# Multi-layer transformer forward pass with several kinds of attention

A Trainium2 kernel in raw Bass, and a series of changes to it. Each change is traced through the code, then its result is given.

The program builds one instruction queue per engine in Python and emits the queues in a single block. The matmuls of `lin_block` take activations split into a high and a low float32r part, and weight blocks are taken in the order of `plan`. An ordering between engines is a token, a semaphore with a count, which a later instruction waits for; `Ring` objects keep such tokens per SBUF buffer, and `bf` keeps them per PSUM bank. Generators in `side` hold small work, such as norms, that `tick` steps between the matmuls of `lin_block`. SBUF areas after `DYN` are laid out again for each phase, with `barrier` between phases.

## The inputs

The reference program's inputs, by name, type and shape:

~~~text
x: float32 [1, 512, 1024]
mem: float32 [1, 256, 1024]
mix_norm_g: float32 [2, 1024]
xattn_norm_g: float32 [2, 1024]
ff_norm_g: float32 [2, 1024]
w_mem_q: float32 [2, 1024, 1024]
mem_q_g: float32 [2, 256]
w_mem_o: float32 [2, 1024, 1024]
w_ff1: float32 [2, 1024, 4096]
w_ff2: float32 [2, 4096, 1024]
mem_tok_norm_g: float32 [1024]
w_mem_kv: float32 [1024, 2048]
mem_k_g: float32 [256]
w_in_e: float32 [1, 1024, 928]
pool_w: float32 [1, 4, 128, 128]
pool_scale: float32 [1, 512]
q_lora_g: float32 [1, 256]
w_uq: float32 [1, 256, 768]
kv_lora_g: float32 [1, 128]
w_ukv: float32 [1, 128, 1024]
mla_q_g: float32 [1, 96]
mla_k_g: float32 [1, 96]
w_out_e: float32 [1, 1024, 1024]
w_qkv_o: float32 [1, 1024, 3072]
na_q_g: float32 [1, 64]
na_k_g: float32 [1, 64]
na_rpb: float32 [1, 16, 15, 31]
w_out_o: float32 [1, 1024, 1024]
c_2: float32 [1, 1024]
ctx_2: float32 [1, 256, 1024]
c_ctx_2: float32 [1024]
ada_w_2: float32 [2, 1024, 6144]
ada_b_2: float32 [2, 6144]
norm1_g_2: float32 [2, 1024]
w_in_2: float32 [2, 1024, 3616]
ret_decay_2: float32 [2, 2, 4]
gla_gate_up_2: float32 [2, 2, 16, 256]
gla_gate_b_2: float32 [2, 2, 256]
gla_norm_g_2: float32 [2, 128]
w_out_2: float32 [2, 1024, 1024]
norm2_g_2: float32 [2, 1024]
w_mlp1_2: float32 [2, 1024, 4096]
w_mlp2_2: float32 [2, 4096, 1024]
final_g_2: float32 [1024]
~~~

## The kernel

This version passes the check below. Parts that the changes do not touch are left out, as marked.

~~~python
from contextlib import ExitStack
import concourse.bass as bass
import numpy as np
from concourse import mybir
F = mybir.dt.float32
R = mybir.dt.float32r
ALU = mybir.AluOpType
ACT = mybir.ActivationFunctionType
AX = mybir.AxisListType.X
EPS = 1e-6
S, C, D = 512, 256, 1024
NEG = -1.0e30
XR = 1408
XOFF = 640
VECS = [("mix_g0", 8), ("mix_g1", 8), ("xat_g0", 8), ("xat_g1", 8), ("ff_g0", 8), ("ff_g1", 8),
        ("mq_g0", 2), ("mq_g1", 2), ("mt_g", 8), ("mk_g", 2), ("pool_s", 4), ("ql_g", 2), ("kvl_g", 1),
        ("mlaq_g", 1), ("mlak_g", 1), ("naq_g", 1), ("nak_g", 1), ("n1_g0", 8), ("n1_g1", 8),
        ("n2_g0", 8), ("n2_g1", 8), ("gla_g0", 1), ("gla_g1", 1), ("fin_g", 8), ("decay", 16),
        ("ada_b0", 48), ("ada_b1", 48), ("cvec", 16)]
VOFF, VN = {}, 0
for _n, _w in VECS:
    VOFF[_n] = VN
    VN += _w
CSTS = [("ident", 128), ("ones", 128), ("blk64", 128), ("perm2d", 128), ("perm96", 128),
        ("LE", 128), ("GE", 128), ("GT", 128), ("LT", 128), ("namask", 64)]
COFF, CN = {}, 0
# ... lines 27 to 29 left out
class Engine:
    def __init__(self, sem):
        self.sem, self.n, self.queue, self.seen = sem, 0, [], {}
    def wait(self, *tokens):
        for t in tokens:
            if t is None:
                continue
            if isinstance(t, list):
                self.wait(*t)
                continue
            sem, value = t
            if self.seen.get(id(sem), 0) < value:
                self.seen[id(sem)] = value
                self.queue.append((None, sem, value))
    def __call__(self, fn, *tokens, inc=True):
# ... lines 45 to 49 left out
        return None
    def last(self):
        return (self.sem, self.n)
    def emit(self, eng):
        for fn, sem, value in self.queue:
            if fn is None:
                eng.wait_ge(sem, value)
            else:
                ins = fn(eng)
                if sem is not None:
                    ins.then_inc(sem, value)
class Loader(Engine):
    def __init__(self):
        super().__init__(None)
        self.count = {}
    def load(self, sem, dst, src, *tokens):
        self.wait(*tokens)
        self.queue.append((lambda e, d=dst, s=src: e.dma_start(d, s), sem, 16))
        self.count[id(sem)] = self.count.get(id(sem), 0) + 16
        return (sem, self.count[id(sem)])
class Ring:
    def __init__(self, bufs):
        self.bufs, self.free, self.i = bufs, [[] for _ in bufs], -1
    def next(self):
        self.i = (self.i + 1) % len(self.bufs)
        return self.i, self.bufs[self.i], self.free[self.i]
def rows(ap):
    return ap.rearrange("(k p) n -> p k n", p=128)
def program(nc, A, out):
    ctx = ExitStack()
    def sem(name):
        return ctx.enter_context(nc.semaphore(name))
    s_pe, s_act, s_dve = sem("s_pe"), sem("s_act"), sem("s_dve")
    s_stg = [sem("s_stg0"), sem("s_stg1")]
    s_out = sem("s_out")
    s_bias = [sem("s_bias0"), sem("s_bias1")]
    s_bounce = sem("s_bounce")
    s_ada = [sem("s_ada0"), sem("s_ada1")]
    pe, act, dve = Engine(s_pe), Engine(s_act), Engine(s_dve)
    sp, pl = Loader(), Loader()
    at = [16512]
    end = 229344
    names = [0]
    def place(shape, dt=F, offset=None):
        names[0] += 1
        n = int(np.prod(shape[1:])) * 4
        if offset is None:
            offset, at[0] = at[0], at[0] + (n + 31) // 32 * 32
        assert offset + n <= end, (shape, offset, n, end)
        return nc.alloc_sbuf_tensor_at(f"t{names[0]}", shape, dt, offset=offset)
# ... lines 100 to 106 left out
    X = place([128, 8, S])
    Y = place([128, 4096])
    CX = Y[:, 0:2048].rearrange("p (k t) -> p k t", k=8)
    memK = Y[:, 0:2048].rearrange("p (k t) -> p k t", k=8)
    memV = Y[:, 2048:4096].rearrange("p (i n) -> p i n", i=2)
    STG = [place([128, 2048]) for _ in range(2)]
    HL = [place([128, 2, 2048], R) for _ in range(2)]
    CST = place([128, CN])
    VEC = place([128, VN])
    MOD = [place([128, 48, 2]) for _ in range(2)]
    GM = place([128, 4, 8])
    SC = place([128, 16, 2])
    SIL = place([128, 8, 2])
    LG = place([128, 48])
    SQ = Ring([place([128, S]) for _ in range(2)])
    RS = Ring([place([128, S]) for _ in range(2)])
    TMP = Ring([place([128, S]) for _ in range(2)])
    ST4 = Ring([place([128, 4]) for _ in range(8)])
    EP = place([128, 1])
    DYN = at[0]
    HRoff = DYN
    HR = place([128, 2, 8, S + C], R, DYN)
    D1 = DYN + 2 * 8 * (S + C) * 4
    D1S = DYN + 2 * 8 * S * 4
    P = [ctx.enter_context(nc.psum_tensor(f"ps{i}", [128, 512], F)) for i in range(8)]
    bf = [[] for _ in range(8)]
    def cst(name, rows_=128, cols=None):
        o = COFF[name]
        w = dict(CSTS)[name] if cols is None else cols
        return CST[0:rows_, o:o + w]
    def vec(name, i=0, n=1, rows_=128):
        o = VOFF[name] + i
        return VEC[0:rows_, o:o + n]
    cur = {"HR": HR}
    def barrier(*engines):
        every = [e.last() for e in (pe, act, dve) if e.n]
        for e in engines or (pe, act, dve, sp, pl):
            e.wait(*every)
    misc = {}
    groups = [0]
    def load(dst, src, *tokens, s=None, new=False):
        if new:
            groups[0] += 1
            misc["group"] = sem(f"s_load{groups[0]}")
        return sp.load(misc["group"] if s is None else s, dst, src, *tokens)
    plan = []
    def p_cols(name, w, c0s):
        for c0 in c0s:
            plan.append((rows(w)[:, :, c0:c0 + 256], 8, 256))
# ... lines 156 to 159 left out
        def f1(j):
            one([(rows(w1)[:, :, 512 * j + 256 * b:512 * j + 256 * b + 256], 8, 256) for b in range(2)])
        def f2(j):
            one([(rows(w2)[:, 4 * j:4 * j + 4, 512 * b:512 * b + 512], 4, 512) for b in range(2)])
        f1(0)
        for j in range(8):
            if j < 7:
                f1(j + 1)
            f2(j)
    q4 = [0, 256, 512, 768]
    p_cols("kv", A["w_mem_kv"], range(0, 2048, 256))
    for l in range(2):
        if l == 0:
            p_cols("in", A["w_in_e"][0], [672, 512, 0, 256])
            p_cols("out", A["w_out_e"][0], q4)
        else:
            p_cols("qkv", A["w_qkv_o"][0], range(0, 3072, 256))
            p_cols("out", A["w_out_o"][0], q4)
        p_cols("mq", A["w_mem_q"][l], q4)
        p_cols("mo", A["w_mem_o"][l], q4)
        p_ff(A["w_ff1"][l], A["w_ff2"][l])
    for l in range(2):
        p_cols("ret", A["w_in_2"][l], range(0, 2048, 256))
        p_cols("gla", A["w_in_2"][l], [2048, 2304, 2560, 2816, 3072, 3328, 3360])
        p_cols("out", A["w_out_2"][l], q4)
        p_ff(A["w_mlp1_2"][l], A["w_mlp2_2"][l])
    class Stream:
# ... lines 187 to 230 left out
    W = Stream()
# ... lines 232 to 235 left out
    def a_fn(o, i, f, *tokens, **kw):
        return act(lambda e: e.activation(o, i, f, **kw), *tokens)
    def exp_ln_tables():
        act.queue.append((lambda e: e.preload_act_table_set("natural_log_exp_and_others"), None, 0))
    def d_tt(o, a, b, op, *tokens):
        return dve(lambda e: e.tensor_tensor(o, a, b, op), *tokens)
    def d_ts(o, a, s1, s2, op0, op1, *tokens):
        return dve(lambda e: e.tensor_scalar(o, a, s1, s2, op0, op1), *tokens) if op1 is not None else \
            dve(lambda e: e.tensor_scalar(o, a, s1, None, op0), *tokens)
# ... lines 245 to 249 left out
        t = a_fn(hi, src, ACT.Copy, *tokens)
        u = d_tt(lo, src, hi.bitcast(F), ALU.subtract, t, *tokens)
        return [t, u]
    def rstds_begin(items, inv_n, rows_):
        res = []
        for ss, t in items:
            i, buf, free = RS.next()
            res.append([ss, i, buf[0:rows_, 0:ss.shape[-1]], t, free])
        for x in res:
            x[3] = a_fn(x[2], x[0], ACT.Ln, x[3], x[4], misc["eps"], bias=EP[0:rows_, 0:1], scale=inv_n)
        for x in res:
            x[4] = d_ts(x[0], x[0], inv_n, EPS, ALU.mult, ALU.add, x[3])
        for x in res:
            x[3] = [x[4], a_fn(x[2], x[2], ACT.Exp, x[3], scale=-0.5)]
        return res
    def rstds_end(res):
        for x in res:
            x[3] = d_stt(x[0], x[2], -0.5, x[0], ALU.mult, ALU.mult, x[3])
            x[3] = d_tt(x[0], x[0], x[2], ALU.mult, x[3])
            x[3] = d_stt(x[2], x[0], 1.5, x[2], ALU.add, ALU.mult, x[3])
        return [(i, o, t, t) for (_, i, o, t, _) in res]
    def rstds(items, inv_n, rows_):
        return rstds_end(rstds_begin(items, inv_n, rows_))
    def rstd(ss, n, inv_n, rows_, tss):
        return rstds([(ss, tss)], inv_n, rows_)[0]
    def sumsq(srcs, ones_, bank, off, n, rows_, tokens):
        o = P[bank][0:rows_, off:off + n]
        for j, s_ in enumerate(srcs):
            i, sq, free = SQ.next()
# ... lines 279 to 283 left out
    def norm_to_hr(streams, tx, outs=None):
        hr = cur["HR"]
        th = [[] for _ in range(8)]
        rs, sums = [], []
        for x, (src, n, t0, gain, shift, ss) in enumerate(streams):
            if ss is None:
                bk = 6 + x
                o, t = sumsq([src[:, k, :] for k in range(8)], cst("ones"), bk, 0, n, 128, tx)
            else:
                bk, o, t = ss
            sums.append((bk, o, t))
        for (bk, _, _), (i, r, t1, t3) in zip(sums, rstds([(o, t) for _, o, t in sums], 1.0 / D, 128)):
            bf[bk] = [t1]
            rs.append((i, r, t3))
        rest = None
        for k in range(8):
            for (src, n, t0, gain, shift, _), (i, r, t3) in zip(streams, rs):
                if outs is not None:
                    th[k].append(d_stt(outs[:, k, :], src[:, k, :], gain(k), r, ALU.mult, ALU.mult, t3))
                    continue
                j, tb, free = TMP.next()
                v = tb[:, 0:n]
                hi, lo = hr[:, 0, k, t0:t0 + n], hr[:, 1, k, t0:t0 + n]
                t = d_stt(v, src[:, k, :], gain(k), r, ALU.mult, ALU.mult, t3, free, tx)
                if shift is None:
                    u = a_fn(hi, v, ACT.Copy, t)
                else:
                    u = a_fn(hi, v, ACT.Identity, t, bias=shift(k))
                if rest is not None:
                    rest()
                def rest(v=v, hi=hi, lo=lo, u=u, j=j, k=k, sh=None if shift is None else shift(k)):
                    if sh is None:
                        w = d_tt(lo, v, hi.bitcast(F), ALU.subtract, u)
                    else:
                        w = d_stt(lo, v, sh, hi.bitcast(F), ALU.add, ALU.subtract, u)
                    TMP.free[j] = [u, w]
                    th[k] += [u, w]
        if rest is not None:
            rest()
        for (i, r, t3) in rs:
            RS.free[i] = [dve.last()]
        return th
# ... lines 326 to 339 left out
    def taken(seg):
        flush_gathered()
        k, t = gathered.pop(seg)
        assert k == 8
        return 6 + seg, P[6 + seg][:, 0:(S, C)[seg]], t
    side = []
    def tick():
        while side:
            try:
                next(side[0])
                return
            except StopIteration:
                side.pop(0)
    def finish_side(g=None):
        while side and (g is None or g in side):
            tick()
    def later(g):
        side.append(g)
        return g
    setno = [0]
    def lin_block(xr, kcs, segs, evac, ncols, th, tiles=None, m0=0, keep=False):
        wv, tw = W.held or W.take()
        if keep:
            W.held = (wv, tw)
        tiles = list(range(ncols // 128)) if tiles is None else tiles
        kc = len(kcs)
        pairs = [tiles[i:i + 2] for i in range(0, len(tiles), 2)]
        held = []
        for pr in pairs:
            base = 3 * setno[0]
            setno[0] ^= 1
            both_views = []
            for mi, m in enumerate(pr):
                c0 = m[0] if isinstance(m, tuple) else 128 * m
                views = []
                for (t0, n) in segs:
                    if n == 512:
                        views.append((P[base + mi][:, :], t0, n, base + mi))
                    else:
                        views.append((P[base + 2][:, 256 * mi:256 * mi + 256], t0, n, base + 2))
                both_views.append((mi, m, c0, views))
            ends = {}
            for kk in range(kc):
                pe.wait(th[kcs[kk]])
                for (mi, m, c0, views) in both_views:
                    for (a, b) in ((0, 0), (0, 1), (1, 0)):
                        first, last = kk == 0 and (a, b) == (0, 0), kk == kc - 1 and (a, b) == (1, 0)
                        for vi, (pv, t0, n, bk) in enumerate(views):
                            opens = first and (n == 512 or mi == 0)
                            t = mm(pv, wv[a][:, kk, c0:c0 + 128], xr[:, b, kcs[kk], t0:t0 + n], opens, last,
                                   tw if first else None, bf[bk] if opens else None,
                                   inc=last and vi == len(views) - 1)
                    if last:
                        ends[mi] = t
                if kk in (kc // 2 - 1, kc - 1):
                    tick()
            for (mi, m, c0, views) in both_views:
                held.append((m, views, ends[mi]))
            lastt = t
            if pr is pairs[-1] and not keep:
                W.give(lastt)
            flush_gathered()
            cf = []
            for (m, views, t) in held:
                if len(segs) > 1 or segs[0][1] != 512:
                    t = lastt
                reads = evac(m0 + m if not isinstance(m, tuple) else m[1],
                             [(pv, t0, n) for (pv, t0, n, bk) in views], t)
                for (pv, t0, n, bk), rt in zip(views, reads):
                    if n == 512:
                        bf[bk] = [rt]
                    else:
                        cf.append((bk, rt))
            for bk in {b for b, _ in cf}:
                bf[bk] = [rt for b, rt in cf if b == bk]
            held = []
    def lin_tok(toks, evac, th, cb):
# ... lines 417 to 421 left out
        for ti, i in enumerate(toks):
# ... lines 423 to 425 left out
            for kk in range(8):
                pe.wait(th[kk])
                for (a, b) in ((0, 0), (0, 1), (1, 0)):
                    lastk = kk == 7 and (a, b) == (1, 0)
# ... lines 430 to 445 left out
    tog = [0]
    def cp(o, i, *tokens, scale=None, who=None):
        tog[0] ^= 1
        if tog[0] if who is None else who:
# ... lines 450 to 461 left out
        def load(self, b):
            if b < 24:
                dst = self.bufs[b % 2][:, :].rearrange("p (k n) -> p k n", k=8)
                self.landed[b] = pl.load(s_ada[b % 2], dst, rows(A["ada_w_2"][self.l])[:, :, 256 * b:256 * b + 256],
                                         self.freed.get(b - 2))
# ... lines 467 to 497 left out
    def feed_forward(segs, th, upd, ada=None):
        T = S + C if ada is None else S
        ar = Area(DYN + 2 * 8 * T * 4)
        HID = Ring([ar([128, 2, 4, T], R) for _ in range(2)])
        slots = {}
        mod = None if ada is None else Modulation(ada, [ar([128, 2048]) for _ in range(2)],
                                                     Ring([ar([128, 2, 256]) for _ in range(2)]))
        def raws():
            if mod is not None:
                mod.step()
        def f1(j):
            i, hid, free = HID.next()
            done = [[] for _ in range(4)]
            def evac(m, views, t):
                rd = []
                for (pv, t0, n) in views:
                    x, tb, fr = TMP.next()
                    v = tb[:, 0:n]
                    u = a_fn(v, pv, ACT.Relu, t, fr)
                    rd.append(u)
                    u = a_fn(v, v, ACT.Square, u)
                    w = split(hid[:, 0, m, t0:t0 + n], hid[:, 1, m, t0:t0 + n], v, u, free)
                    TMP.free[x] = w
                    done[m] += w
                return rd
            for b in range(2):
                lin_block(cur["HR"], list(range(8)), segs, evac, 256, th, m0=2 * b)
                raws()
            slots[j] = (i, hid, done)
        def f2(j):
            i, hid, done = slots[j]
            for b in range(2):
                lin_block(hid, list(range(4)), segs, upd(j == 7), 512, done, m0=4 * b)
                HID.free[i] = [pe.last()]
                raws()
        f1(0)
        for j in range(8):
            if j < 7:
                f1(j + 1)
            f2(j)
    def softmax_attention(nh, nk, SB, PT, scores, scale, bias, vw, vm, done_in, outp, release=None,
                          sbanks=(0, 1, 6)):
        kts = nk // 128
        th = [[] for _ in range(8)]
        hs, hp = {}, {}
        at_s, at_t = [0], [0]
        behind = []
        def sc(h):
            si, sb, sfree = SB.next()
            ready = done_in(h)
            nrm = []
            hs[h] = (si, sb, nrm)
            for qt in range(4):
                bk = sbanks[at_s[0] % len(sbanks)]
                at_s[0] += 1
                o = P[bk][:, 0:nk]
                prs = scores(h, qt)
                for x, (l, r) in enumerate(prs):
                    t = mm(o, l, r, x == 0, x == len(prs) - 1, ready, bf[bk] if x == 0 else None,
                           inc=x == len(prs) - 1)
                if qt == 3 and release is not None:
                    release(h, t)
                k, st, stf = ST4.next()
                s_ = sb[:, qt, :]
                if bias is not None:
                    bt, bw = bias(h, qt)
                    t = d_stt(s_.rearrange("p (a b) -> p a b", b=64), o.rearrange("p (a b) -> p a b", b=64), scale,
                              bt, ALU.mult, ALU.add, t, bw, sfree, stf)
                    bf[bk] = [t]
# ... lines 567 to 575 left out
                def divide(s_=s_, st=st, k=k, t=t, nrm=nrm):
                    t = dve(lambda e, a=st[:, 3:4], b=st[:, 2:3]: e.reciprocal(a, b), t)
                    t = d_ts(s_, s_, st[:, 3:4], None, ALU.mult, None, t)
                    ST4.free[k] = [t]
                    nrm.append(t)
                behind[:] = [divide]
                for f in before:
                    f()
                yield
        def tp(h):
            si, sb, nrm = hs[h]
            pi, ptb, pfree = PT.next()
            ev = []
            hp[h] = (pi, ptb, ev)
            for kt in range(kts):
                bk = (2, 3, 7)[at_t[0] % len(sbanks)]
                at_t[0] += 1
                for qt in range(4):
                    t = tr(P[bk][:, 128 * qt:128 * qt + 128], sb[:, qt, 128 * kt:128 * kt + 128],
                           nrm[qt], bf[bk] if qt == 0 else None, inc=qt == 3)
                    if kt == kts - 1 and qt == 3:
                        SB.free[si] = [t]
                    if qt == 3:
                        u = cp(ptb[:, kt, :], P[bk][:, :], t, pfree, who=1)
                        bf[bk] = [u]
                        ev.append(u)
                    if (4 * kt + qt) % kts == kts - 1:
                        yield
# ... lines 604 to 634 left out
        return th
    def head_norm(srcs, n, ones_, inv_n, rows_, gains, dsts, tok, res, bank=6):
        sq = []
        for s_ in srcs:
# ... lines 639 to 649 left out
        RS.free[i] = [res[-1]]
    def rotate(x, n, perm, rows_, cos, sin, tok, bank=7):
        o = P[bank][0:rows_, 0:n]
        t = mm(o, perm, x, True, True, tok, bf[bank], inc=True)
# ... lines 654 to 660 left out
        return t3
    def add_x(segs_dst, scale=None):
        def update(last):
            def evac(m, views, t):
                rd = []
                for si, (pv, t0, n) in enumerate(views):
                    dst = segs_dst[si][:, m, :]
                    if scale is None:
                        u = d_tt(dst, pv, dst, ALU.add, t, xt[0])
                    else:
                        u = d_stt(dst, pv, scale(m, si), dst, ALU.mult, ALU.add, t, xt[0])
                    if last:
                        gather(si, dst, n, u)
                    rd.append(u)
                return rd
            return evac
        return update
    xt = [None]
    lat = [(0, S)]
    both = [(0, S), (S, C)]
    misc["eps"] = dve(lambda e: e.memset(EP[:, :], EPS))
    t_c = load(CST[:, :], A["cst"], new=True)
    ar = Area(D1)
    XIN = [ar([128, D]) for _ in range(4)]
    MIN = [ar([128, D]) for _ in range(2)]
    MT = ar([128, 8, C])
    for i in range(2):
        t_x = load(MIN[i][:, :], A["mem"][0, 128 * i:128 * i + 128, :])
    t_v = load(VEC[:, :], A["vec"], new=True)
    W.pump(0)
    for i in range(4):
        t_x2 = load(XIN[i][:, :], A["x"][0, 128 * i:128 * i + 128, :])
    pe.wait(t_x)
    def transpose_in(tiles, dst):
        n = 128 * len(tiles)
# ... lines 696 to 722 left out
    def transposes_of_x():
        pe.wait(t_x2)
        xt[0] = []
        for k in range(8):
# ... lines 727 to 736 left out
    ZB = place([128, 128], F, D1 + 60000)
    tz = dve(lambda e: e.memset(ZB[0:1, :], 0.0))
    n_rpb = 16 * 64 * 465
    t = load(A["bounce"][0:128].rearrange("(a n) -> a n", a=1), ZB[0:1, :], tz, s=s_bounce)
    t = load(A["bounce"][128 + n_rpb:256 + n_rpb].rearrange("(a n) -> a n", a=1), ZB[0:1, :], tz, s=s_bounce)
    for h in range(0, 16, 4):
        t = load(A["bounce"][128 + 29760 * h:128 + 29760 * (h + 4)].rearrange("(h c n) -> h c n", h=4, c=64),
                 bass.AP(A["na_rpb"].tensor, 465 * h, [[465, 4], [0, 64], [1, 465]]), s=s_bounce)
    misc["bounce"] = t
    memt, memn = [], []
    def squares_of_x():
        for k in range(0, 8, 2):
            sq = []
            for kk in (k, k + 1):
                i, b, free = SQ.next()
                sq.append((i, b, a_fn(b[:, :], X[:, kk, :], ACT.Square, free, xt[0])))
            yield
            for j, (i, b, t) in enumerate(sq):
                t = mm(P[7][:, :], cst("ones"), b[:, :], k + j == 0, k + j == 7, t, bf[7] if k + j == 0 else None,
                       inc=True)
                SQ.free[i] = [t]
        misc["x"] = (7, P[7][:, :], t)
    gx = later(squares_of_x())
    def ev_k(m, views, t):
# ... lines 761 to 776 left out
    def pool_and_mla():
        barrier(act, dve, sp)
        HR = cur["HR"]
        th = norm_to_hr([(X, S, 0, lambda k: vec("mix_g0", k), None, misc["x"])], xt[0])
        ar = Area(D1S)
        M = ar([128, 2, 8, S], R)
        CQ = ar([128, 2, S])
        CKV = ar([128, S])
        KR = ar([128, S])
        U = ar([128, S + 32])
        U2 = ar([128, S + 32])
        INV = ar([128, 4, S])
        PW = ar([128, 4, 128])
        WQ = ar([128, 2, 768])
        WKV = ar([128, 1024])
        PB = ar([128, 2, S])
# ... lines 793 to 800 left out
        tq, tkv = [], []
        def mix(m, tb, t1):
            yield
            o = P[6 + m % 2][:, :]
# ... lines 805 to 808 left out
            mt[m] = [t3]
        def ev(m, views, t):
            pv = views[0][0]
            if m < 4:
# ... lines 813 to 840 left out
                    later(head_norm(v, S, cst("ones"), 1.0 / 256, 128, [vec("ql_g", 0), vec("ql_g", 1)], v,
                                    [got[4], got[5]], tq, bank=6))
            elif m == 6:
                got[m] = d_cp(CKV[:, :], pv, t)
                later(head_norm([CKV[:, :]], S, cst("ones"), 1.0 / 128, 128, [vec("kvl_g", 0)], [CKV[:, :]],
                                [got[6]], tkv, bank=7))
            else:
                got[m] = a_fn(KR[64:96, :], pv[96:128, :], ACT.Copy, t)
            return [got[m]]
        lin_block(HR, list(range(8)), lat, ev, 256, th, tiles=[(96, 6), (128, 7)])
        for b in (2, 0, 1):
            lin_block(HR, list(range(8)), lat, ev, 256, th, m0=2 * b)
        barrier(act, dve, sp)
        a2, a3 = Area(HRoff), Area(D1S + 2 * 16384 + 8192)
        CS = a2([96, S])
        SN = a2([96, S])
        SB = Ring([a2([128, 4, S]) for _ in range(2)])
        V = a3([128, 4, 512])
        QK = Ring([a2([96, 2, S]), a3([96, 2, S])])
        PT = Ring([a2([128, 4, S]), ar([128, 4, S])])
        WKVh = WKV[:, :].rearrange("p (h n) -> p h n", n=128)
# ... lines 862 to 865 left out
        def prep(h):
            i, b, free = QK.next()
            x = [b[:, 0, :], b[:, 1, :]]
            ones_ = cst("ones", 96, 96)
            for kk in range(2):
                t = mm(P[6][0:96, :], WQ[:, kk, 96 * h:96 * h + 96], CQ[:, kk, :], kk == 0, kk == 1,
                       bf[6] if kk == 0 else None, tq, inc=kk == 1)
            u0 = a_fn(x[0], P[6][0:96, :], ACT.Copy, t, free)
            bf[6] = [u0]
            t = mm(P[7][0:64, :], WKVh[:, h, 0:64], CKV[:, :], True, True, bf[7], tkv, inc=True)
            u1 = a_fn(x[1][64:96, :], KR[64:96, :], ACT.Copy, free)
            u1 = a_fn(x[1][0:64, :], P[7][0:64, :], ACT.Copy, t, free)
            bf[7] = [u1]
            yield
            sq = []
            for a, u in ((0, u0), (1, u1)):
                j, sb_, fr = SQ.next()
                sq.append((j, sb_[0:96, :], a_fn(sb_[0:96, :], x[a], ACT.Square, fr, u)))
            yield
            sums = []
            for a in range(2):
                j, v, t = sq[a]
                t = mm(P[6 + a][0:96, :], ones_, v, True, True, t, bf[6 + a], inc=True)
                SQ.free[j] = [t]
                sums.append((P[6 + a][0:96, :], t))
            res = []
            begun = rstds_begin(sums, 1.0 / 96, 96)
            bf[6] = bf[7] = [pe.last()]
            yield
            for a, (j, r, t1, t3) in enumerate(rstds_end(begun)):
                bf[6 + a] = [t1]
                res.append([d_stt(x[a], x[a], vec(("mlaq_g", "mlak_g")[a], 0, 1, 96), r, ALU.mult, ALU.mult, t3)])
                RS.free[j] = res[a]
            yield
            done = [rotate(x[a], S, cst("perm96", 96, 96), 96, CS[:, :], SN[:, :], res[a] + [tr_], bank=6 + a)
                    for a in range(2)]
            qk[h] = (i, x[0], x[1], done)
        def value(i):
            t = mm(P[i][:, :].rearrange("p (h n) -> p h n", n=64), CKV[:, 128 * i:128 * i + 128], WKVh[:, :, 64:128],
                   True, True, bf[i], tkv, inc=True)
            u = cp(V[:, i, :], P[i][:, :], t)
            bf[i] = [u]
            tv.append(u)
        finish_side()
        g0, g1, g2, g3 = prep(0), prep(1), gens[2], gens[3]
        for g in (g2, g3):
            next(g)
        next(g0)
        next(g0)
        next(g1)
        value(0)
        value(1)
        next(g0)
        value(2)
        value(3)
        next(g0)
        next(g1)
        next(g0, None)
        next(g1)
        next(g1)
        next(g2, None)
        next(g3, None)
        next(g1, None)
        preps[0] = preps[1] = None
        def scores(h, qt):
            i, q, k, t = qk[h]
            return [(q[:, 128 * qt:128 * qt + 128], k[:, :])]
        def release(h, t):
            QK.free[qk[h][0]] = [t]
            if h + 2 < 8:
                preps[h + 2] = later(prep(h + 2))
        def ready(h):
            if preps[h] is not None:
                finish_side(preps[h])
            return tv + qk[h][3]
# ... lines 941 to 951 left out
    def neighbourhood():
        barrier()
        HR = cur["HR"]
        th = norm_to_hr([(X, S, 0, lambda k: vec("mix_g1", k), None, taken(0))], xt[0])
        ar = Area(D1S)
        M = place([128, 2, 8, S], R, ar.at)
        Q = ar([128, 8, S])
        K = ar([128, 8, S])
        V = ar([128, 4, D])
        gens, nt = {}, [[] for _ in range(8)]
        def ev(m, views, t):
            dst = (Q if m < 8 else K)[:, m % 8, :]
            u = cp(dst, views[0][0], t)
# ... lines 965 to 976 left out
        SB = Ring([a2([128, 4, S]) for _ in range(2)])
        PT = Ring([a2([128, 4, S]) for _ in range(2)])
        BT = Ring([a2([128, 16, 64]) for _ in range(2)])
# ... lines 980 to 994 left out
        bias_mask(0)
        def bias(h, qt):
            i, b, u = bt[h]
            if qt == 0 and h < 15:
# ... lines 999 to 1005 left out
        def scores(h, qt):
            a, b = hp(h)
            return [(Q[a:b, h // 2, 128 * qt:128 * qt + 128], K[a:b, h // 2, :])]
# ... lines 1009 to 1012 left out
    def mem_attention(l):
        barrier()
        HR = cur["HR"]
        th = norm_to_hr([(X, S, 0, lambda k: vec(f"xat_g{l}", k), None, taken(0))], xt[0])
        ar = Area(D1S)
        Q = ar([128, 8, S])
        SB = Ring([ar([128, 4, 256]) for _ in range(2)])
        PT = Ring([ar([128, 2, S]) for _ in range(2)])
        tqs = []
        def ev(m, views, t):
            u = cp(Q[:, m, :], views[0][0], t)
            tqs.append(u)
# ... lines 1025 to 1037 left out
        t2 = softmax_attention(4, 256, SB, PT,
                               lambda h, qt: [(Q[:, 2 * h + j, 128 * qt:128 * qt + 128], memK[:, 2 * h + j, :])
                                              for j in range(2)],
                               1.0 / 16, None, lambda h, kt, m: memV[:, kt, 256 * h + 128 * m:256 * h + 128 * m + 128],
                               2, ready, lambda h, m: (0, 128, HR, 2 * h + m))
        return HR, t2
    def project_out(xr, segs, th, upd):
        for b in range(4):
            lin_block(xr, list(range(8)), segs, upd(True), 256, th, m0=2 * b)
        xt[0] = [dve.last()]
    def out_split(dst, k, r0, r1, src, tok):
        t = a_fn(dst[r0:r1, 0, k, 0:S], src, ACT.Copy, tok)
        return [t, d_tt(dst[r0:r1, 1, k, 0:S], src, dst[r0:r1, 0, k, 0:S].bitcast(F), ALU.subtract, t)]
    for e in (dve, pe, act):
        e.wait(t)
    cur["HR"] = place([128, 2, 8, S], R, DYN)
    for l in range(2):
        xr, th = pool_and_mla() if l == 0 else neighbourhood()
        project_out(xr, lat, th, add_x([X]))
        xr, th = mem_attention(l)
        project_out(xr, lat, th, add_x([X]))
        barrier()
        th = norm_to_hr([(X, S, 0, lambda k: vec(f"ff_g{l}", k), None, taken(0))], xt[0])
        feed_forward(lat, th, add_x([X]), ada=l)
        xt[0] = [dve.last()]
    barrier()
    cur["HR"] = HR
    ar = Area(D1)
    CIN = [ar([128, D]) for _ in range(2)]
    for i in range(2):
        t_x = load(CIN[i][:, :], A["ctx_2"][0, 128 * i:128 * i + 128, :], new=i == 0)
    pe.wait(t_x)
    transpose_in(CIN, CX)
    barrier()
    def modulation(l, which, norm):
        o = 24 * which
        for c in range(2):
            t = d_stt(GM[:, c, :], MOD[l][:, o + 8:o + 16, c], 1.0, vec(norm, 0, 8), ALU.add, ALU.mult)
        return t
    def norm_mod(l, which, norm, ctx_too):
        t = modulation(l, which, norm)
        o = 24 * which
        streams = [(X, S, 0, lambda k: GM[:, 0, k:k + 1], lambda k: MOD[l][:, o + k, 0:1], taken(0))]
        if ctx_too:
            streams.append((CX, C, S, lambda k: GM[:, 1, k:k + 1], lambda k: MOD[l][:, o + k, 1:2],
                            taken(1) if 1 in gathered or any(p[0] == 1 for p in pending) else None))
        return norm_to_hr(streams, [t, xt[0]])
    def hybrid(l, need_ctx):
        T = S + C
        barrier()
        th = norm_mod(l, 0, f"n1_g{l}", True)
        ar = Area(D1)
        MR = ar([128, 4, T])
        Q = ar([128, 4, T])
        K = ar([128, 4, T])
        V = ar([128, 6, 512])
        CT = ar([128, XR])
        DR = ar([128, XR])
        segs_q = both if need_ctx else lat
        t_r = load(CT[:, 0:S], A["cos2d"], new=True)
        t_r = load(CT[:, S:2 * S], A["sin2d"])
# ... lines 1099 to 1115 left out
        def ev_gate(dst, off):
            def ev(m, views, t):
                return [a_fn(dst[:, m - off, t0:t0 + n], pv, ACT.Silu, t) for (pv, t0, n) in views]
            return ev
        def ev_v(dst, scale=None):
            def ev(i, pv, t, cb):
                return cp(dst[:, i, 256 * cb:256 * cb + 256], pv, t, who=i // 2 % 2)
            return ev
# ... lines 1124 to 1135 left out
        def finish(h, o_t, views, dst):
            held = []
            for (bk, pv, t0, n) in views:
                j, tb, fr = TMP.next()
                v = tb[:, 0:n]
                t = a_fn(v, pv, ACT.Copy, o_t, fr)
                bf[bk] = [t]
                held.append((j, v, t, t0, n))
            for (j, v, t, t0, n) in held:
                yield
                o = P[7][:, 0:n]
                t = mm(o, cst("ones"), v, True, True, t, bf[7], inc=True)
                t = d_stt(v, o, -1.0 / 128, v, ALU.mult, ALU.add, t)
                bf[7] = [t]
                yield
                i, sq, free = RS.next()
                t = a_fn(sq[:, 0:n], v, ACT.Square, free, t)
                o = P[6][:, 0:n]
                t2 = mm(o, cst("ones"), sq[:, 0:n], True, True, t, bf[6], inc=True)
                RS.free[i] = [t2]
                begun = rstds_begin([(o, t2)], 1.0 / 128, 128)
                yield
                i, r, t1, t3 = rstds_end(begun)[0]
                bf[6] = [t1]
                t = d_tt(v, v, r, ALU.mult, t3)
                RS.free[i] = [t]
                t = d_tt(dst[:, h, t0:t0 + n], v, dst[:, h, t0:t0 + n], ALU.mult, t)
                TMP.free[j] = [t]
        tct = {}
        def weights(h):
            lf, lb = LG[:, 8 * l + h:8 * l + h + 1], LG[:, 8 * l + 4 + h:8 * l + 5 + h]
            tct[h] = []
            for c0, c1 in ((640, 1152), (256, 640), (1152, 1408), (0, 256)):
                v, r = CT[:, c0:c1], DR[:, c0:c1]
                t = d_ts(v, r, lb, None, ALU.mult, None, dve.last())
                t = d_stt(v, r, lf, v, ALU.mult, ALU.min, t)
                tct[h].append((c0, c1, a_fn(v, v, ACT.Exp, t)))
        def part(h, c0, n):
            return [t for (a, b, t) in tct[h] if a < c0 + n and c0 < b]
        def key_scores(x, h, i, q0, n):
# ... lines 1176 to 1190 left out
            return j, a, t
        def key_values(h, i, q0, n, first, last, j, a, t):
            ob = 2 + 2 * (h % 2) + (q0 > 0)
            t = mm(P[ob][:, 0:n], V[:, i, 128 * h:128 * h + 128], a[:, 0:n], first, last, t,
# ... lines 1195 to 1203 left out
        for x, task in enumerate(tasks):
            now = nxt
            if x + 1 < len(tasks):
                nxt = key_scores(x + 1, *tasks[x + 1][0:4])
            t = key_values(*task, *now)
            tick()
            h = task[0]
            if x + 1 == len(tasks) or tasks[x + 1][0] != h:
                ob = 2 + 2 * (h % 2)
                views = [(ob, P[ob][:, :], 0, S)] + ([(ob + 1, P[ob + 1][:, 0:C], S, C)] if need_ctx else [])
                finish_side()
                later(finish(h, t, views, MR))
                tick()
        barrier(act, dve, sp)
        ar = Area(D1 + 4 * T * 4)
        MG = ar([128, 4, T])
        GQ = ar([128, 2, T])
        GK = ar([128, 2, T])
        KT = ar([128, 6, 256])
        GV = ar([128, 6, 512])
        DT = ar([33, T])
        UP = ar([33, 512])
        rest = ar.at
        t_up = load(UP[:, :], A[f"up{l}"], new=True)
# ... lines 1228 to 1235 left out
        def ev_d(m, views, t):
            return [a_fn(DT[0:32, t0:t0 + n], pv[96:128, :], ACT.Copy, t) for (pv, t0, n) in views]
        lin_block(HR, list(range(8)), segs_q, ev_gqk, 256, th, m0=0)
        lin_block(HR, list(range(8)), both, ev_gqk, 256, th, m0=2, keep=True)
        lin_tok(list(range(6)), ev_v(KT), th, 0)
        for b in range(2):
            lin_tok(list(range(6)), ev_v(GV), th, b)
        for b in range(2):
            lin_block(HR, list(range(8)), segs_q, ev_gate(MG, 0), 256, th, m0=2 * b)
        exp_ln_tables()
        lin_block(HR, list(range(8)), both, ev_d, 256, th, tiles=[(128, 0)])
        dve(lambda e: e.memset(DT[32:33, :], 1.0))
        barrier()
        for e in (pe,):
            e.wait(t_up)
        a2 = AreaPair(Area(HRoff), HRoff + 49152, Area(rest))
        G = a2([128, 6, 256])
        QD = a2([128, 2, T])
        KI = a2([128, 2, T])
        KE = a2([128, 6, 256])
        STT = a2([128, 2, 12, 128])
        O = a2([128, 4, T])
        DEC = a2([128, 2, 12])
        qtiles = range(6) if need_ctx else range(4)
        tg = {}
        tk_e = {}
        def gates(d):
            endm = ("GT", "LT")[d]
            free_g = pe.last()
            tg[d], tk_e[d] = [], []
            for i in range(6):
# ... lines 1267 to 1417 left out
        for h in range(4):
            items = [(sums[(h, t0)][1], sums[sums[(h, t0)][0]]) for (t0, n) in segs_q]
            for (t0, n), (i, r, t1, t3) in zip(segs_q, rstds(items, 1.0 / 128, 128)):
# ... lines 1421 to 1424 left out
                RS.free[i] = [t]
                u = a_fn(HR[:, 0, 4 + h, t0:t0 + n], v, ACT.Copy, t)
                if rest is not None:
                    rest()
                def rest(h=h, t0=t0, n=n, v=v, u=u):
                    th[4 + h] += [u, d_tt(HR[:, 1, 4 + h, t0:t0 + n], v, HR[:, 0, 4 + h, t0:t0 + n].bitcast(F),
                                          ALU.subtract, u)]
        rest()
        setno[0] = 0
        sd = [X[:, :, :], CX]
        project_out(HR, segs_q, th, add_x(sd, lambda m, si: MOD[l][:, 16 + m, si:si + 1]))
        barrier()
        th = norm_mod(l, 1, f"n2_g{l}", need_ctx)
        feed_forward(segs_q, th, add_x(sd, lambda m, si: MOD[l][:, 40 + m, si:si + 1]))
        xt[0] = [dve.last()]
    hybrid(0, True)
    hybrid(1, False)
    barrier()
    ar = Area(D1)
    XN = ar([128, 8, S])
    OT = [ar([128, D]) for _ in range(4)]
    tn = norm_to_hr([(X, S, 0, lambda k: vec("fin_g", k), None, taken(0))], xt[0], outs=XN)
    for i in range(4):
        ev = []
        for half in range(2):
            bk = 2 * (i % 2) + half
            for k in range(4):
                kk = 4 * half + k
                t = tr(P[bk][:, 128 * k:128 * k + 128], XN[:, kk, 128 * i:128 * i + 128], tn[kk],
                       bf[bk] if k == 0 else None, inc=k == 3)
            u = cp(OT[i][:, 512 * half:512 * half + 512], P[bk][:, :], t)
            bf[bk] = [u]
            ev.append(u)
        t_o = load(out[0, 128 * i:128 * i + 128, :], OT[i][:, :], ev, s=s_out)
    sp.wait(t_o)
    assert W.takes == len(plan), (W.takes, len(plan))
    with nc.Block() as block:
        @block.sync
        def _(e):
            sp.emit(e)
        @block.tensor
        def _(e):
            pe.emit(e)
        @block.scalar
        def _(e):
            act.emit(e)
        @block.vector
        def _(e):
            dve.emit(e)
        @block.gpsimd
        def _(e):
            pl.emit(e)
# ... lines 1477 to 1526 left out
NAMES = ["x", "mem", "w_mem_q", "w_mem_o", "w_ff1", "w_ff2", "w_mem_kv", "w_in_e", "pool_w", "w_uq", "w_ukv",
# ... lines 1528 to 1560 left out
def build(nc, arrays):
    A = {n: nc.dram_tensor(f"in_{n}", x.shape, F, kind="ExternalInput").ap() for n, x in arrays.items()}
    A["bounce"] = nc.dram_tensor("bounce", (16 * 64 * 465 + 256,), F).ap()
    out = nc.dram_tensor("out_0", (1, S, D), F, kind="ExternalOutput").ap()
# ... lines 1565 to 1574 left out
~~~

## The check

Each version is built for the chip and then run in the instruction-level simulator with its race detector on. The run must end, and the outputs must be finite and agree with the reference within bounds. A version can fail by a data race (a PSUM bank conflict among them), a semaphore race, a deadlock, NaN or inf, wrong values, a read of memory that it has not written, or a refusal by the build. The simulator fills memory that was never written with NaN and refuses most reads of bytes that still belong to an earlier tile.

## Change 1, to the kernel above

~~~diff
--- before.py
+++ after.py
@@ -75,7 +75,11 @@
         return self.i, self.bufs[self.i], self.free[self.i]
 def rows(ap):
     return ap.rearrange("(k p) n -> p k n", p=128)
+MARKS = []
+NPE = [0]
 def program(nc, A, out):
+    def mark(n):
+        MARKS.append((n, sum(1 for q in pe.queue if q[0] is not None)))
     ctx = ExitStack()
     def sem(name):
         return ctx.enter_context(nc.semaphore(name))
@@ -122,12 +126,12 @@
     RS = Ring([place([128, S]) for _ in range(2)])
     TMP = Ring([place([128, S]) for _ in range(2)])
     ST4 = Ring([place([128, 4]) for _ in range(8)])
-    EP = place([128, 1])
     DYN = at[0]
     HRoff = DYN
     HR = place([128, 2, 8, S + C], R, DYN)
     D1 = DYN + 2 * 8 * (S + C) * 4
     D1S = DYN + 2 * 8 * S * 4
+    print("DYN", DYN, "left", end - DYN)
     P = [ctx.enter_context(nc.psum_tensor(f"ps{i}", [128, 512], F)) for i in range(8)]
     bf = [[] for _ in range(8)]
     def cst(name, rows_=128, cols=None):
@@ -256,11 +260,11 @@
             i, buf, free = RS.next()
             res.append([ss, i, buf[0:rows_, 0:ss.shape[-1]], t, free])
         for x in res:
-            x[3] = a_fn(x[2], x[0], ACT.Ln, x[3], x[4], misc["eps"], bias=EP[0:rows_, 0:1], scale=inv_n)
+            x[3] = d_ts(x[0], x[0], inv_n, EPS, ALU.mult, ALU.add, x[3])
         for x in res:
-            x[4] = d_ts(x[0], x[0], inv_n, EPS, ALU.mult, ALU.add, x[3])
+            x[3] = a_fn(x[2], x[0], ACT.Ln, x[3], x[4])
         for x in res:
-            x[3] = [x[4], a_fn(x[2], x[2], ACT.Exp, x[3], scale=-0.5)]
+            x[3] = a_fn(x[2], x[2], ACT.Exp, x[3], scale=-0.5)
         return res
     def rstds_end(res):
         for x in res:
@@ -363,6 +367,7 @@
             W.held = (wv, tw)
         tiles = list(range(ncols // 128)) if tiles is None else tiles
         kc = len(kcs)
+        lastt = None
         pairs = [tiles[i:i + 2] for i in range(0, len(tiles), 2)]
         held = []
         for pr in pairs:
@@ -536,7 +541,7 @@
                 f1(j + 1)
             f2(j)
     def softmax_attention(nh, nk, SB, PT, scores, scale, bias, vw, vm, done_in, outp, release=None,
-                          sbanks=(0, 1, 6)):
+                          sbanks=(0, 1, 6, 6)):
         kts = nk // 128
         th = [[] for _ in range(8)]
         hs, hp = {}, {}
@@ -548,7 +553,7 @@
             nrm = []
             hs[h] = (si, sb, nrm)
             for qt in range(4):
-                bk = sbanks[at_s[0] % len(sbanks)]
+                bk = sbanks[at_s[0] % min(3, len(sbanks))]
                 at_s[0] += 1
                 o = P[bk][:, 0:nk]
                 prs = scores(h, qt)
@@ -588,7 +593,7 @@
             ev = []
             hp[h] = (pi, ptb, ev)
             for kt in range(kts):
-                bk = (2, 3, 7)[at_t[0] % len(sbanks)]
+                bk = (2, 3, 7)[at_t[0] % 3] if len(sbanks) == 4 else 2 + at_t[0] % 2
                 at_t[0] += 1
                 for qt in range(4):
                     t = tr(P[bk][:, 128 * qt:128 * qt + 128], sb[:, qt, 128 * kt:128 * kt + 128],
@@ -678,7 +683,6 @@
     xt = [None]
     lat = [(0, S)]
     both = [(0, S), (S, C)]
-    misc["eps"] = dve(lambda e: e.memset(EP[:, :], EPS))
     t_c = load(CST[:, :], A["cst"], new=True)
     ar = Area(D1)
     XIN = [ar([128, D]) for _ in range(4)]
@@ -743,6 +747,7 @@
         t = load(A["bounce"][128 + 29760 * h:128 + 29760 * (h + 4)].rearrange("(h c n) -> h c n", h=4, c=64),
                  bass.AP(A["na_rpb"].tensor, 465 * h, [[465, 4], [0, 64], [1, 465]]), s=s_bounce)
     misc["bounce"] = t
+    mark('memkv')
     memt, memn = [], []
     def squares_of_x():
         for k in range(0, 8, 2):
@@ -1052,14 +1057,20 @@
         e.wait(t)
     cur["HR"] = place([128, 2, 8, S], R, DYN)
     for l in range(2):
+        mark(f'mix{l}')
         xr, th = pool_and_mla() if l == 0 else neighbourhood()
+        mark('out')
         project_out(xr, lat, th, add_x([X]))
+        mark('mem')
         xr, th = mem_attention(l)
+        mark('memout')
         project_out(xr, lat, th, add_x([X]))
+        mark('ff')
         barrier()
         th = norm_to_hr([(X, S, 0, lambda k: vec(f"ff_g{l}", k), None, taken(0))], xt[0])
         feed_forward(lat, th, add_x([X]), ada=l)
         xt[0] = [dve.last()]
+    mark('ctxin')
     barrier()
     cur["HR"] = HR
     ar = Area(D1)
@@ -1084,6 +1095,7 @@
         return norm_to_hr(streams, [t, xt[0]])
     def hybrid(l, need_ctx):
         T = S + C
+        mark('B2proj_ret')
         barrier()
         th = norm_mod(l, 0, f"n1_g{l}", True)
         ar = Area(D1)
@@ -1161,6 +1173,7 @@
                 RS.free[i] = [t]
                 t = d_tt(dst[:, h, t0:t0 + n], v, dst[:, h, t0:t0 + n], ALU.mult, t)
                 TMP.free[j] = [t]
+        mark('ret')
         tct = {}
         def weights(h):
             lf, lb = LG[:, 8 * l + h:8 * l + h + 1], LG[:, 8 * l + 4 + h:8 * l + 5 + h]
@@ -1215,6 +1228,7 @@
                 later(finish(h, t, views, MR))
                 tick()
         barrier(act, dve, sp)
+        mark('proj_gla')
         ar = Area(D1 + 4 * T * 4)
         MG = ar([128, 4, T])
         GQ = ar([128, 2, T])
@@ -1248,6 +1262,7 @@
         barrier()
         for e in (pe,):
             e.wait(t_up)
+        mark('gla')
         a2 = AreaPair(Area(HRoff), HRoff + 49152, Area(rest))
         G = a2([128, 6, 256])
         QD = a2([128, 2, T])
~~~

The change moves the epsilon addition of `rstds_begin` from the `Ln` bias, whose `EP` buffer it removes, to a preceding `d_ts`, rewrites the bank selection of `softmax_attention`, and adds marks. Two things are to be checked: whether `Ln`, `Exp` and the later writes of `x[0]` stay ordered by tokens, and whether score and transpose banks stay distinct for every `sbanks` passed.

The first loop over `res` in `rstds_begin` issues `d_ts(x[0], x[0], inv_n, EPS, ALU.mult, ALU.add, x[3])`, which waits for the matmul that made the sum, and keeps the vector token in `x[3]`. `Ln` is given `x[3], x[4]`: that token and the free list of the `RS` buffer it writes. `Exp` waits for `Ln`, and the `d_stt` of `rstds_end` that overwrites `x[0]` waits for `Exp`. Each link is a token, so the order holds, and the value is still `ss * inv_n + EPS`. `EP` took 32 bytes; `DYN` drops by 32 and the offsets derived from it follow.

The default is now `(0, 1, 6, 6)`. Scores index it modulo `min(3, 4)` = 3, which gives banks 0, 1 and 6; length four gives transposes `(2, 3, 7)`. For a two-entry tuple scores go modulo 2 and transposes use `2 + at_t[0] % 2`, banks 2 and 3, exactly what `(2, 3, 7)[at_t[0] % 2]` gave. Three entries only lose bank 7. No transpose gains a bank. `mark` only appends counts.

Verdict: it passes the check.

Result: the version passed the check.

## Change 2, on top of change 1

~~~diff
--- before.py
+++ after.py
@@ -911,6 +911,8 @@
             u = cp(V[:, i, :], P[i][:, :], t)
             bf[i] = [u]
             tv.append(u)
+        for i in range(4):
+            value(i)
         finish_side()
         g0, g1, g2, g3 = prep(0), prep(1), gens[2], gens[3]
         for g in (g2, g3):
@@ -918,18 +920,14 @@
         next(g0)
         next(g0)
         next(g1)
-        value(0)
-        value(1)
         next(g0)
-        value(2)
-        value(3)
+        next(g2, None)
+        next(g3, None)
         next(g0)
         next(g1)
         next(g0, None)
         next(g1)
         next(g1)
-        next(g2, None)
-        next(g3, None)
         next(g1, None)
         preps[0] = preps[1] = None
         def scores(h, qt):
@@ -1446,14 +1444,17 @@
                                           ALU.subtract, u)]
         rest()
         setno[0] = 0
+        mark('B2out')
         sd = [X[:, :, :], CX]
         project_out(HR, segs_q, th, add_x(sd, lambda m, si: MOD[l][:, 16 + m, si:si + 1]))
+        mark('B2ff')
         barrier()
         th = norm_mod(l, 1, f"n2_g{l}", need_ctx)
         feed_forward(segs_q, th, add_x(sd, lambda m, si: MOD[l][:, 40 + m, si:si + 1]))
         xt[0] = [dve.last()]
     hybrid(0, True)
     hybrid(1, False)
+    mark('last')
     barrier()
     ar = Area(D1)
     XN = ar([128, 8, S])
@@ -1473,6 +1474,7 @@
         t_o = load(out[0, 128 * i:128 * i + 128, :], OT[i][:, :], ev, s=s_out)
     sp.wait(t_o)
     assert W.takes == len(plan), (W.takes, len(plan))
+    NPE[0] = sum(1 for q in pe.queue if q[0] is not None)
     with nc.Block() as block:
         @block.sync
         def _(e):
~~~

The change issues all four `value` calls before `finish_side`, moves the final steps of `g2` and `g3` to just after the third step of `g0`, and adds marks. Two things are to be checked: whether `tkv` already holds the tokens of the normalised `CKV` when `value` reads it, and whether `P[6]` and `P[7]` keep the sums of `g0` from `rstds_begin` to `rstds_end`.

The block with `tiles=[(96, 6), (128, 7)]` runs first, and its evacuation queues `head_norm` on `CKV` with `tkv`. The blocks for `b in (2, 0, 1)` follow, each with one pair of tiles and two calls of `tick` in its `kk` loop, so at least six more calls of `tick` precede `value`. In PSUM `value` writes only `P[0]` to `P[3]`; the fault below does not depend on `tkv`.

The third step of `g0` puts its sums in partitions 0 to 95 of `P[6]` and `P[7]`. `rstds_begin` then queues `d_ts`, which rewrites those sums in place on the vector engine. The step ends with `bf[6] = bf[7] = [pe.last()]`, a tensor-engine token that does not cover that `d_ts`.

Next comes `next(g2, None)`. In `mix`, `o = P[6 + m % 2][:, :]` is `P[6]` for index 2, so a matmul writes all of bank 6 while `d_ts` may still be on it. The Trainium skill's PSUM page states that two engines on one bank and quadrant at once collide. Even without the collision, `rstds_end` would then read the product of `mix` as its sum.

Verdict: it fails with a data race.

Result: the version failed with a data race.

~~~text
PsumBankConflict: PSUM bank conflict (core 0): PE WRITE(ps6) and the earlier DVE WRITE(ps6) both use PSUM bank 6, partitions 0-31, and nothing orders them: the earlier instruction is DVE instruction #169 and engine PE is only synchronized with DVE instructions through #166. Two engines may not access one 2048-byte PSUM bank within the same 32-partition quadrant at the same time, reads included and whether or not their bytes overlap (here partitions 0-95 on DVE and 0-127 on PE): the bank is one single-ported RAM per partition and the hardware does not arbitrate. On trn2 the NEFF runs to completion and NRT reports TRAINIUM_NC_ERROR_TYPE_PSUM_COLLISION (NRT_EXEC_COMPLETED_WITH_ERR, code 1004), a colliding read can return corrupted data and a colliding Activation or DVE write is mostly dropped; measured for every pairing of a PE write, an Activation read or write and a DVE read or write in one block, clean across quadrants and across banks. Order the two with a semaphore wait, or put them on different banks. (neuron-cc's scheduler fences such pairs, in a pass concourse does not run; Tile serializes the accesses to each PSUM bank.)
[cut]
~~~

## Change 3, on top of change 1

~~~diff
--- before.py
+++ after.py
@@ -367,7 +367,6 @@
             W.held = (wv, tw)
         tiles = list(range(ncols // 128)) if tiles is None else tiles
         kc = len(kcs)
-        lastt = None
         pairs = [tiles[i:i + 2] for i in range(0, len(tiles), 2)]
         held = []
         for pr in pairs:
@@ -541,7 +540,7 @@
                 f1(j + 1)
             f2(j)
     def softmax_attention(nh, nk, SB, PT, scores, scale, bias, vw, vm, done_in, outp, release=None,
-                          sbanks=(0, 1, 6, 6)):
+                          sbanks=(0, 1, 6)):
         kts = nk // 128
         th = [[] for _ in range(8)]
         hs, hp = {}, {}
@@ -553,7 +552,7 @@
             nrm = []
             hs[h] = (si, sb, nrm)
             for qt in range(4):
-                bk = sbanks[at_s[0] % min(3, len(sbanks))]
+                bk = sbanks[at_s[0] % len(sbanks)]
                 at_s[0] += 1
                 o = P[bk][:, 0:nk]
                 prs = scores(h, qt)
@@ -747,7 +746,6 @@
         t = load(A["bounce"][128 + 29760 * h:128 + 29760 * (h + 4)].rearrange("(h c n) -> h c n", h=4, c=64),
                  bass.AP(A["na_rpb"].tensor, 465 * h, [[465, 4], [0, 64], [1, 465]]), s=s_bounce)
     misc["bounce"] = t
-    mark('memkv')
     memt, memn = [], []
     def squares_of_x():
         for k in range(0, 8, 2):
@@ -1057,15 +1055,10 @@
         e.wait(t)
     cur["HR"] = place([128, 2, 8, S], R, DYN)
     for l in range(2):
-        mark(f'mix{l}')
         xr, th = pool_and_mla() if l == 0 else neighbourhood()
-        mark('out')
         project_out(xr, lat, th, add_x([X]))
-        mark('mem')
         xr, th = mem_attention(l)
-        mark('memout')
         project_out(xr, lat, th, add_x([X]))
-        mark('ff')
         barrier()
         th = norm_to_hr([(X, S, 0, lambda k: vec(f"ff_g{l}", k), None, taken(0))], xt[0])
         feed_forward(lat, th, add_x([X]), ada=l)
@@ -1228,7 +1221,6 @@
                 later(finish(h, t, views, MR))
                 tick()
         barrier(act, dve, sp)
-        mark('proj_gla')
         ar = Area(D1 + 4 * T * 4)
         MG = ar([128, 4, T])
         GQ = ar([128, 2, T])
@@ -1262,7 +1254,6 @@
         barrier()
         for e in (pe,):
             e.wait(t_up)
-        mark('gla')
         a2 = AreaPair(Area(HRoff), HRoff + 49152, Area(rest))
         G = a2([128, 6, 256])
         QD = a2([128, 2, T])
@@ -1446,14 +1437,17 @@
                                           ALU.subtract, u)]
         rest()
         setno[0] = 0
+        mark('B2out')
         sd = [X[:, :, :], CX]
         project_out(HR, segs_q, th, add_x(sd, lambda m, si: MOD[l][:, 16 + m, si:si + 1]))
+        mark('B2ff')
         barrier()
         th = norm_mod(l, 1, f"n2_g{l}", need_ctx)
         feed_forward(segs_q, th, add_x(sd, lambda m, si: MOD[l][:, 40 + m, si:si + 1]))
         xt[0] = [dve.last()]
     hybrid(0, True)
     hybrid(1, False)
+    mark('last')
     barrier()
     ar = Area(D1)
     XN = ar([128, 8, S])
@@ -1473,6 +1467,7 @@
         t_o = load(out[0, 128 * i:128 * i + 128, :], OT[i][:, :], ev, s=s_out)
     sp.wait(t_o)
     assert W.takes == len(plan), (W.takes, len(plan))
+    NPE[0] = sum(1 for q in pe.queue if q[0] is not None)
     with nc.Block() as block:
         @block.sync
         def _(e):
~~~

The change restores the three-entry `sbanks` default and its modulo while keeping the length-four test for transpose banks, drops the `lastt` initialisation, and edits marks. Two things are to be checked: whether transposes alternating over `P[2]` and `P[3]` wait through `bf` for each earlier evacuation, and whether `lastt` is assigned before every use in `lin_block`.

With the default back at three entries, `len(sbanks) == 4` is false and `tp` takes `2 + at_t[0] % 2`: banks 2, 3, 2, 3 over successive key tiles. In each tile the transpose with `qt == 0` is given `bf[bk]` and the one with `qt == 3` increments. `cp(ptb[:, kt, :], P[bk][:, :], t, pfree, who=1)` waits for that increment, and `bf[bk] = [u]` follows with no `yield` between them. The third tile, on bank 2 again, therefore waits for the copy of the first. Scores use `sbanks[at_s[0] % len(sbanks)]`, modulo 3 over banks 0, 1 and 6, and each first matmul waits for its own `bf[bk]`. The two sets share no bank.

In `lin_block`, `lastt = t` stands after the `kk` loop of every pair. Its uses, `W.give(lastt)` and `t = lastt`, come later in the same trip of the loop over `pairs`. With no pairs neither use would run, so the removed `lastt = None` was never read. The edited marks and `NPE[0]` only count queue entries.

Verdict: it passes the check.

Result: the version passed the check.

## Change 4, to the kernel above

~~~diff
--- before.py
+++ after.py
@@ -128,6 +128,7 @@
     HR = place([128, 2, 8, S + C], R, DYN)
     D1 = DYN + 2 * 8 * (S + C) * 4
     D1S = DYN + 2 * 8 * S * 4
+    print("DYN", DYN, "left", end - DYN)
     P = [ctx.enter_context(nc.psum_tensor(f"ps{i}", [128, 512], F)) for i in range(8)]
     bf = [[] for _ in range(8)]
     def cst(name, rows_=128, cols=None):
@@ -256,11 +257,11 @@
             i, buf, free = RS.next()
             res.append([ss, i, buf[0:rows_, 0:ss.shape[-1]], t, free])
         for x in res:
-            x[3] = a_fn(x[2], x[0], ACT.Ln, x[3], x[4], misc["eps"], bias=EP[0:rows_, 0:1], scale=inv_n)
+            x[3] = d_ts(x[0], x[0], inv_n, EPS, ALU.mult, ALU.add, x[3])
         for x in res:
-            x[4] = d_ts(x[0], x[0], inv_n, EPS, ALU.mult, ALU.add, x[3])
+            x[3] = a_fn(x[2], x[0], ACT.Ln, x[3], x[4])
         for x in res:
-            x[3] = [x[4], a_fn(x[2], x[2], ACT.Exp, x[3], scale=-0.5)]
+            x[3] = a_fn(x[2], x[2], ACT.Exp, x[3], scale=-0.5)
         return res
     def rstds_end(res):
         for x in res:
~~~

The change makes `rstds_begin` scale and add `EPS` with `d_ts` before a plain `Ln`, in place of `Ln` with the `EP` bias, and prints the remaining space. Two things are to be checked: whether `Ln` waits for both the `d_ts` on `x[0]` and the `RS` buffer's free tokens, and whether `Ln` has read `x[0]` before `rstds_end` overwrites it.

`rstds_begin` first stores `x[3]` as the token of the sum's matmul and `x[4]` as the `RS` buffer's free list. The new first loop over `res` issues `d_ts` on `x[0]` after that matmul and replaces `x[3]` by its vector token; `x[4]` is no longer overwritten. `Ln` is called with `x[3], x[4]`, and `Engine.wait` unpacks a list, so `Ln` waits for the scaled sum and for the last readers of the buffer it writes.

`Ln` returns an ACT token, `Exp` waits for it, and `x[3]` becomes the token of `Exp`. The first write of `rstds_end`, `d_stt(x[0], x[2], -0.5, x[0], ALU.mult, ALU.mult, x[3])`, waits for `Exp`. The Trainium skill's PSUM page says that an increment attached to an engine instruction fires at its completion, so `Ln` has finished reading `x[0]` by then. The sum held is `ss * inv_n + EPS`, which is what the former `Ln` bias and scale computed and what the refinement needs. `EP` stays allocated and unread, and `print` queues nothing.

Verdict: it passes the check.

Result: the version passed the check.

## Change 5, on top of change 4

~~~diff
--- before.py
+++ after.py
@@ -171,7 +171,7 @@
     p_cols("kv", A["w_mem_kv"], range(0, 2048, 256))
     for l in range(2):
         if l == 0:
-            p_cols("in", A["w_in_e"][0], [672, 512, 0, 256])
+            p_cols("in", A["w_in_e"][0], [0, 256, 672, 512])
             p_cols("out", A["w_out_e"][0], q4)
         else:
             p_cols("qkv", A["w_qkv_o"][0], range(0, 3072, 256))
~~~

The change reorders the column offsets of the `w_in_e` entries in the weight plan to 0, 256, 672, 512 and alters nothing else. Two things are to be checked: whether the plan order matches the order in which the `lin_block` calls of `pool_and_mla` take weights, and whether tiles 6 and 7, at column offsets 96 and 128, read from the entry that starts at 672.

`lin_block` calls `W.take()` with no column argument, so a block gets the next entry of `plan`. In `pool_and_mla` the calls are `tiles=[(96, 6), (128, 7)]`, then `b` = 2, 0, 1. The plan now supplies the entries that start at 0, 256, 672 and 512, in that order. Block `b` = 2, which makes `CQ` from tiles 4 and 5, gets columns 256 to 511 instead of 512 to 767. Block 0 gets the entry at 672 instead of 0, and block 1 the one at 512 instead of 256.

Tiles 6 and 7 slice offsets 96 and 128 of their entry. From the entry at 672 that means columns 768 to 895 for `CKV` and 800 to 927 for the tile whose last 32 rows feed `KR`. From the entry at 0 it means columns 96 to 223 and 128 to 255.

All four entries have shape `8, 256`, and the number of takes is unchanged, so the assert on `W.takes`, the tokens and the banks are unaffected. The kernel runs to its end with each of these four blocks computed from the wrong columns.

Verdict: it gives wrong values.

Result: the version gave wrong values.

~~~text
output 0 (1, 512, 1024): relative error 1.373e+00 (under 2e-2 is asked for); farthest at (0, 451, 570): 44.25196075439453 for -42.14101791381836
~~~
